# A change to a kernel

A Trainium2 kernel in Tile. Each change is traced through the code before it is run; then its result is given, and at the end why.

## The inputs

From the reference program:

~~~python
D_MODEL = 1024
BATCH = 1
SEQ = 256
DEPTH = 2
GRID_W = 64
CTX_LEN = 256
HEAD_DIM = 64
ROPE_THETA = 10000.0
A_HEADS = 6
A_KV_HEADS = 2
B_CH = 256
CONV_W = 31
C_HEADS = 6
C_KV_HEADS = 2
WINDOW = 128
BLOCK = 128
A_Q = A_HEADS * HEAD_DIM
A_KV = A_KV_HEADS * HEAD_DIM
C_Q = C_HEADS * HEAD_DIM
C_KV = C_KV_HEADS * HEAD_DIM
D_MIX = A_Q + B_CH + C_Q
D_IN = A_Q + 2 * A_KV + 2 * B_CH + C_Q + 2 * C_KV
N_GROUPS = 4
EXPERTS_PER_GROUP = 8
N_EXPERTS = N_GROUPS * EXPERTS_PER_GROUP
TOP_K = 2
D_EXPERT = 512
MOE_CHUNK = 256
N_MOD = 6
EPS = 1e-6
ATTN_SCALE = HEAD_DIM ** -0.5
kernel_name = "hymba_diffusion_hybrid_hmoe"
_drawn_inputs = setup_inputs
def setup_inputs(seed: int = 0) -> dict:
    key = jax.random.key(seed)
    ks = jax.random.split(key, 32)
    f32 = jnp.float32
    def nrm(k, shape, scale):
        return jax.random.normal(k, shape, f32) * scale
    D = D_MODEL
    return {
        "x": nrm(ks[0], (BATCH, SEQ, D), 1.0),
        "c": nrm(ks[1], (BATCH, D), 1.0),
        "ctx": nrm(ks[2], (BATCH, CTX_LEN, D), 1.0),
        "c_ctx": nrm(ks[3], (D,), 1.0),
        "norm1_g": 1.0 + nrm(ks[4], (DEPTH, D), 0.05),
        "norm2_g": 1.0 + nrm(ks[5], (DEPTH, D), 0.05),
        "w_mod": nrm(ks[6], (DEPTH, D, N_MOD * D), 0.5 * D ** -0.5),
        "b_mod": nrm(ks[7], (DEPTH, N_MOD * D), 0.02),
        "w_in": nrm(ks[8], (DEPTH, D, D_IN), D ** -0.5),
        "q_norm_g": 1.0 + nrm(ks[9], (DEPTH, HEAD_DIM), 0.05),
        "k_norm_g": 1.0 + nrm(ks[10], (DEPTH, HEAD_DIM), 0.05),
        "conv_w": nrm(ks[11], (DEPTH, CONV_W, 1, B_CH), CONV_W ** -0.5),
        "conv_b": nrm(ks[12], (DEPTH, B_CH), 0.02),
        "conv_ln_g": 1.0 + nrm(ks[13], (DEPTH, B_CH), 0.05),
        "conv_ln_b": nrm(ks[14], (DEPTH, B_CH), 0.02),
        "sink": nrm(ks[15], (DEPTH, C_HEADS), 0.5),
        "w_out": nrm(ks[16], (DEPTH, D_MIX, D), D_MIX ** -0.5),
        "w_group": nrm(ks[17], (DEPTH, D, N_GROUPS), D ** -0.5),
        "b_group": nrm(ks[18], (DEPTH, N_GROUPS), 0.01),
        "w_expert": nrm(ks[19], (DEPTH, D, N_EXPERTS), D ** -0.5),
        "b_expert": nrm(ks[20], (DEPTH, N_EXPERTS), 0.01),
        "w_gate": nrm(ks[21], (DEPTH, N_EXPERTS, D, D_EXPERT), D ** -0.5),
        "w_up": nrm(ks[22], (DEPTH, N_EXPERTS, D, D_EXPERT), D ** -0.5),
        "w_down": nrm(ks[23], (DEPTH, N_EXPERTS, D_EXPERT, D), D_EXPERT ** -0.5),
        "final_g": 1.0 + nrm(ks[24], (D,), 0.05),
    }
def setup_inputs(seed=0):
    import zlib
    import numpy as np
    out = dict(_drawn_inputs(seed))
    spreads = {}
    factors = {'norm1_g': 4.501,
     'q_norm_g': 8.0,
     'k_norm_g': 8.0,
     'conv_b': 7.155,
     'conv_ln_g': 4.529,
     'conv_ln_b': 8.0,
     'sink': 8.0,
     'b_group': 5.672,
     'b_expert': 5.447}
    for name, (base, spread) in spreads.items():
        noise = np.random.default_rng([zlib.crc32(name.encode()), seed]).standard_normal(out[name].shape)
        drawn = base * np.exp(spread * noise) if base else spread * noise
        out[name] = __import__('jax').numpy.asarray(drawn.astype(out[name].dtype))
    for name, factor in factors.items():
        out[name] = (out[name] * factor).astype(out[name].dtype)
    return out
~~~

## The kernel

This version passes the check below. Parts that the changes do not touch are left out, as marked.

~~~python
from contextlib import ExitStack
import numpy as np
import concourse.bass as bass
import concourse.tile as tile
from concourse import mybir
from concourse.bass import ds
from concourse._compat import with_exitstack
F32 = mybir.dt.float32
F32R = mybir.dt.float32r
BF = mybir.dt.bfloat16
I32 = mybir.dt.int32
AF = mybir.ActivationFunctionType
# ... lines 13 to 16 left out
D = 1024
KC = D // 128
# ... lines 19 to 30 left out
def trunk(ctx: ExitStack, tc: tile.TileContext, t_in, rope, out, cfg):
    nc = tc.nc
    pe, ve, sc, gp, sp = nc.tensor, nc.vector, nc.scalar, nc.gpsimd, nc.sync
# ... lines 34 to 37 left out
    sm = ctx.enter_context(tc.tile_pool(name="sm", bufs=2))
    rt = ctx.enter_context(tc.tile_pool(name="rt", bufs=1))
    k4 = ctx.enter_context(tc.tile_pool(name="k4", bufs=cfg["k4"]))
    k2 = {t: ctx.enter_context(tc.tile_pool(name="k2" + t, bufs=n)) for t, n in cfg["k2"].items() if t != "a"}
# ... lines 42 to 46 left out
    def K2(name, shape=(128, 512), dt=F32, tag="t"):
        t = k2[tag].tile([shape[0], 256 if tag == "m" else 512], dt, tag="k2" + tag, name=name)
        n = int(np.prod(shape[1:]))
        t = t[:, :n]
        if len(shape) == 3:
            t = t.rearrange("p (a b) -> p a b", a=shape[1])
        elif len(shape) == 4:
            t = t.rearrange("p (a b c) -> p a b c", a=shape[1], b=shape[2])
        return t
# ... lines 56 to 60 left out
    def slot(name):
        turn[0] += 1
        return ring.tile([128, 2048], F32, tag=f"ring{turn[0] % cfg['ring']}", name=name)
# ... lines 64 to 78 left out
    def load_rows_two(srcs, name):
        vs = [slot(name).rearrange("p (k f) -> p k f", f=512) for _ in srcs]
# ... lines 81 to 84 left out
    def load_two(srcs, name):
        vs = [slot(name).rearrange("p (k f) -> p k f", f=512) for _ in srcs]
# ... lines 87 to 147 left out
    for i in range(4):
# ... lines 149 to 151 left out
        xtok.append(t)
# ... lines 153 to 176 left out
    def sqrt_table(after):
        sc.activation(sm.tile([128, 1], F32, name="warm"), after[:, 0:1], AF.Sqrt, scale=0.0)
    csil = K2("csil", (16, 128))
    sc.activation(csil, vec0, AF.Silu)
    sqrt_table(ident)
    pv = P1("pv0")
    pe.transpose(pv[:, 0:16], csil, ident[:16, :16])
    scT = per.tile([128, KC, 32], F32, name="scT")
# ... lines 185 to 190 left out
    xT = per.tile([128, KC, 512], F32, name="xT")
    ssq0 = per.tile([128, 4], F32, name="ssq0")
    for i in range(4):
        scr = K4("sqs")
        sc.activation(scr, xtok[i], AF.Square, accum_out=ssq0[:, i:i + 1])
        pt = P2("xt")
        for k in range(KC):
# ... lines 198 to 213 left out
    mod = [per.tile([128, 6, KC, 2], F32, name=f"mod{l}") for l in range(DEPTH)]
    amod = [per.tile([128, 2, KC, 2], F32, name=f"amod{l}") for l in range(DEPTH)]
    pick = ident.rearrange("p (q r) -> p q r", r=32)[:, :, 0:2]
    def mod_load(l, m, c0, nc, load=load_k):
        f = 128 * nc
        nr = (1024 if load is load_k4 else 2048) // f * 128
        ws = [load(wmod_d[l][nr * a:nr * a + nr, 1024 * m + 128 * c0:1024 * m + 128 * c0 + f], "wm") for a in range(D // nr)]
        b = max(nc // 4, 1)
        n, nq = 128 * b, nc // b
        def compute(two=False, eng=gp, between=None, p=None):
# ... lines 224 to 226 left out
            for k in range(KC * nq // 4):
                for q in range(4):
                    kq = k + q // nq * 4
                    c = q % nq * n
                    pe.matmul(p[0][32 * q:32 * q + 32], scT[:, kq, :], ws[128 * kq // nr][:, kq % (nr // 128), c:c + n],
                              start=k == 0, stop=k == KC * nq // 4 - 1)
# ... lines 233 to 257 left out
    def fill(two=False):
        if todo:
            f = mod_load(*todo.pop(0), 0, 8)
            with tc.high_priority(offset=-cfg["fpri"]):
                f(two)
    def finish_mods(l, m):
        while todo and todo[0] <= (l, m):
            fill()
# ... lines 266 to 280 left out
    def modulate(l, r):
# ... lines 282 to 287 left out
        def mul(k):
            if k % 2 == 0:
                hs.append(K4("hT", (128, 2, 512), F32R))
                ls.append(K4("hL", (128, 2, 512), F32R))
# ... lines 292 to 300 left out
        def shift(k):
            t = ts.pop(k)
# ... lines 303 to 314 left out
    class Splits:
        def __init__(self, w, n, chunks=range(KC), ahead=2, tag="w"):
            self.w, self.n, self.todo, self.made, self.tag = w, n, list(chunks), [], tag
            for _ in range(ahead):
                self.more()
        def more(self):
            if self.todo:
                self.made.append(split_w(self.w(self.todo.pop(0)), self.n, "w", self.tag))
        def next(self):
            self.more()
            return self.made.pop(0)
    def cfg_eng(key):
        pool = cfg.get(key, "v")
# ... lines 328 to 367 left out
    def layer(l):
        last = l == DEPTH - 1
        NT = 2 if last else 4
        N = 128 * NT
# ... lines 372 to 376 left out
        wr = rt.tile([128, KC, 64], F32, name="wr")
# ... lines 378 to 384 left out
        def load_kv(j):
            if j % 2 == 0:
                wkv.append(slot("wkv").rearrange("p (k f) -> p k f", f=512))
# ... lines 388 to 391 left out
        def load_u(j):
            wu.append(load_k4(w[256 * j:256 * j + 256, 640:1152], "wU"))
        first = []
        if l > 0:
            early = mod_load(*todo.pop(0), 0, 8)
# ... lines 397 to 406 left out
        k2["a"] = conv_pools.enter_context(tc.tile_pool(name=f"k2a{l}", bufs=cfg["k2"]["a"]))
# ... lines 408 to 411 left out
        def gate(m, pa, pb):
            sg = K2("sg")
            sc.activation(sg[:, :N], pb, AF.Sigmoid)
            ve.tensor_tensor(gpad[:, m, :NS, PAD:PAD + SEQ], pa.rearrange("p (s t) -> p s t", t=SEQ),
                             sg[:, :N].rearrange("p (s t) -> p s t", t=SEQ), op=OP.mult)
# ... lines 417 to 424 left out
        def product_u(pu, k, parts):
            for b in range(2):
                for n, (ww, hh) in enumerate(passes(k, *parts)):
                    pe.matmul(pu[:, b], ww[:, 128 * b:128 * b + 128], hh(k, 0, N), start=k == 0 and n == 0,
                              stop=k == KC - 1 and n == 2)
        if l > 0:
            h_mul(0)
            h_scale(0)
            ws = Splits(wKV, 512)
            trans.close()
            with tc.high_priority(offset=-cfg["fpri"]):
# ... lines 436 to 438 left out
        pk = [P1("pkv") for _ in range(4)]
        muls = list(range(l, KC))
        def mul_to(k):
            while muls and muls[0] <= k:
                h_mul(muls.pop(0))
        cf = cfg["fill"][l]
        cv = cfg["cv"][l]
        def product_kv(k, wh, wl, tiles=range(4)):
            for i in tiles:
                for n, (ww, hh) in enumerate(passes(k, wh, wl)):
                    pe.matmul(pk[i], hh(k, 128 * i, 128), ww, start=k == 0 and n == 0, stop=k == KC - 1 and n == 2)
            if l > 0 and k in cf[0]:
                fill(True)
        order = ExitStack()
        if l == 0:
# ... lines 454 to 473 left out
            for k in range(0, KC, 2):
# ... lines 475 to 477 left out
                if k + 2 < KC:
# ... lines 479 to 487 left out
        else:
            for k in range(KC):
                if k + 1 < KC:
# ... lines 491 to 493 left out
                product_kv(k, *ws.next())
# ... lines 495 to 501 left out
        for i in range(4):
# ... lines 503 to 506 left out
            kns.append(kn)
        todo_steps = []
        ca = K4("ca", (128, 2, 512))
        def tap(m, t):
            a = ca[:, m, :N].rearrange("p (s t) -> p s t", t=SEQ)
# ... lines 512 to 522 left out
        def between(k):
            n = phase[0]
            with tc.manual_schedule(engines={ET.DVE}):
                for _ in range(cfg["st"][l][n][k]):
                    if todo_steps:
                        todo_steps.pop(0)()
                conv(cv[n][k])
            if k in cf[1 + n]:
                fill(n == 2)
        def project_q(g):
            if g == 0:
                t2 = [P2("pq") for _ in range(NS)]
# ... lines 535 to 538 left out
            ws = Splits(wQ, 384)
            for k in range(KC):
                wh, wl = ws.next()
                for i in range(NT):
                    for n, (ww, hh) in enumerate(passes(k, wh, wl)):
                        pe.matmul(pq[i], hh(k, 128 * i, 128), ww, start=k == 0 and n == 0, stop=k == KC - 1 and n == 2)
                between(k)
            return pq
        kH = [K4("kH", (128, 2, 512), F32R) for _ in range(2)]
        kL = [K4("kL", (128, 2, 512), F32R) for _ in range(2)]
# ... lines 549 to 572 left out
        dsts = [[K4("qT", (128, 2, 512), F32R) for _ in range(3)] for _ in range(2)]
# ... lines 574 to 597 left out
        def gated_unit():
            if l == 0:
                pu = P2("pu")
                parts = [split_u(k, 1) for k in range(2)]
                for k in range(KC):
                    if k + 2 < KC:
                        parts.append(split_u(k + 2, 1))
# ... lines 605 to 608 left out
            ws = Splits(load_1024(w[:, 640:1152], "wU"), 512)
            pu = P2("pu")
            pu = [pu[:, o // 2, N * (o % 2):N * (o % 2) + N] for o in range(4)]
            for k in range(KC):
                wh, wl = ws.next()
                for o in range(4):
                    for n, (ww, hh) in enumerate(passes(k, wh, wl)):
                        pe.matmul(pu[o], ww[:, 128 * o:128 * o + 128], hh(k, 0, N), start=k == 0 and n == 0 and o % 2 == 0,
                                  stop=k == KC - 1 and n == 2 and o % 2 == 1)
# ... lines 618 to 620 left out
        def first_queries():
            pqs.append(project_q(0))
            for i in range(NT):
                qn = K2("qn", (128, 6, 64))
                sc.copy(qn, heads_of(pqs[0][i]))
                q0.append(qn)
            todo_steps.extend([query_rstd] + [lambda i=i: query_tile(0, i, phase[0] == 2) for i in range(NT)])
        todo_steps += [key_rstd] + [lambda i=i: key_tile(i, phase[0] == 2) for i in range(4)]
        for f in (gated_unit, first_queries) if cfg["u1"][l] else (first_queries, gated_unit):
            f()
            phase[0] += 1
        pqs.append(project_q(1))
# ... lines 633 to 635 left out
        def conv_norm():
            p = P1("cm")
            for m in range(2):
                pe.matmul(p[:, :N], onesc, ca[:, m, :N], start=m == 0, stop=m == 1)
            sq2 = K2("csq")
            for m in range(2):
                ve.tensor_tensor(ca[:, m, :N], ca[:, m, :N], p[:, :N], op=OP.subtract)
            q = K2("csq1")
            sc.activation(sq2[:, :N], ca[:, 0, :N], AF.Square)
            sc.activation(q[:, :N], ca[:, 1, :N], AF.Square)
            ve.tensor_tensor(sq2[:, :N], sq2[:, :N], q[:, :N], op=OP.add)
            sums.append(sq2)
            r = rstd(sum_squares(NT, "css"), NT, 256, f"cn{NT}")
            pr = P1("cr")
            row_bcast(pr, r, NT)
            for m in range(2):
                ve.tensor_tensor(ca[:, m, :N], ca[:, m, :N], pr[:, :N], op=OP.mult)
                y = K2("cy")
                sc.activation(y[:, :N], ca[:, m, :N], AF.Silu, bias=vb[:, 8 + 2 * l + m:9 + 2 * l + m],
                              scale=vb[:, 4 + 2 * l + m:5 + 2 * l + m])
                sc.copy(cH[:, m, :N], y[:, :N])
                ve.tensor_tensor(cL[:, m, :N], y[:, :N], cH[:, m, :N].bitcast(F32), op=OP.subtract)
            sqrt_table(y)
# ... lines 659 to 725 left out
        for g in range(2):
            for j in range(3):
                for i in range(2 if last else 3):
                    unit(g, j, i)
                    if later:
                        later.pop(0)()
                    n += 1
                    if n in cf[4]:
                        fill()
        conv_norm()
        conv_pools.close()
        def mixed(c):
            if c in (3, 4):
                return cH[:, c - 3, :N], cL[:, c - 3, :N]
            g, j = c // 5, c % 5
            return qT[g](j, 0, N), qT[g](3 + j, 0, N)
        def chunked(a):
            return a.rearrange("t (a p k) -> t a k p", a=2, k=4)
        def bcast_row(m, s, name, of=lambda a: a):
            t = K4(name)
            p = P2(name)
            for k in range(KC):
# ... lines 748 to 752 left out
        def router_bias():
            p = P1("pcb")
            for k in range(KC):
                pe.matmul(p[0:2, :64], mod[l][:, 3, k, :], wr[:, k, :], start=k == 0, stop=k == KC - 1)
# ... lines 757 to 768 left out
        def load_wo(oh):
            t = [slot("wo").rearrange("p (c f) -> p c f", f=512) for _ in range(2)]
# ... lines 771 to 788 left out
        def residual(o, po):
# ... lines 790 to 792 left out
            q = sq_[o] = square(o, N)
            if 0 < o < KC - 2:
                gp.tensor_tensor(sq_[0][:, :N], sq_[0][:, :N], q[:, :N], op=OP.add)
            if o % 2 == 0:
                uT.append(K4("uT", (128, 2, 512)))
# ... lines 798 to 800 left out
        def logits(k):
            for hf in range(2):
                pe.matmul(pl[64 * hf:64 * hf + 64, :nn], wrA[hf % NS][:, k, :], xT[:, k, nn * hf:nn * hf + nn],
                          start=k == 0, stop=k == KC - 1)
# ... lines 805 to 807 left out
        def gate_up(m, a, e, pr):
            return (wgate_d, wup_d)[m][l, 2 * pr + e][512 * a:512 * a + 512].rearrange("(p k) f -> p k f", k=4)
        def down(a, e, pr):
            return wdown_d[l, 2 * pr + e][256 * a:256 * a + 256].rearrange("(k p) d -> p k d", p=128)
        def down_half(h, e, pr):
            return wdown_d[l, 2 * pr + e][:, 512 * h:512 * h + 512].rearrange("(k p) d -> p k d", p=128)
        keys = [(p, m, a, e) for p in range(2) for m in range(3) for a in range(2) for e in range(2)]
        def weights_of(pr, m, a, e):
            return down(a, e, pr) if m == 2 else gate_up(m, a, e, pr)
        def preload():
            key = keys.pop(0)
            pre[key] = load_rows(weights_of(*key), "wp")
        def preload_k4():
            key = keys.pop(0)
# ... lines 822 to 824 left out
            for b in range(2):
                v = K4("wp", (128, n, src.shape[2]))
                sp.dma_start(v, src[:, n * b:n * b + n])
                t.append(v)
            pre[key] = t
        if cfg["xs"]:
            key = keys.pop(cfg["xk"])
# ... lines 832 to 835 left out
        late_mod = mod_load(*todo.pop(0), 0, 8) if todo else None
        for _ in range(cfg["ring"]):
            preload()
        def first_half(cs):
            for c in cs:
                w = split_w(wo[0](c), 512, "w")
                for o in range(4):
                    product(pp2[o // 2][:, o % 2, :N], o, c, w)
        first_half(order[:6])
        cb = router_bias()
        po_ = [P1("pwo") for _ in range(4)]
        for i in range(cfg["wo1"]):
            w = split_w(wo[1](order[i]), 512, "w")
            for o in range(4):
                product(po_[o][:, :N], o, order[i], w)
        first_half(order[6:])
        late = {}
        for c in order[cfg["wo1"]:]:
# ... lines 854 to 860 left out
        for s in range(NS):
            t = K2("wrA", (128, KC, 64))
            gp.tensor_tensor(t, wr, amod[l][:, 1, :, s, None].to_broadcast([128, KC, 64]), op=OP.mult)
            wrA.append(t)
        Brow = []
        for c in order[cfg["wo1"]:4]:
            for o in range(4):
                product(po_[o][:, :N], o, c, late[c])
        for i in range(4):
            residual(i, pp2[i // 2][:, i % 2])
        Brow.append(bcast_row(3, 0, "Brow", chunked))
        pl = P2("pl")[:, 0]
        for o in range(4):
# ... lines 874 to 876 left out
            for i in range(4):
                product(po_[o][:, :N], o, order[4 + i], late[order[4 + i]])
            if o == 0 and NS > 1:
                Brow.append(bcast_row(3, 1, "Brow", chunked))
# ... lines 881 to 895 left out
        hH = [K4("hH", (128, 1024), F32R) for _ in range(NT)]
        hL = [K4("hL", (128, 1024), F32R) for _ in range(NT)]
        def tokens(t):
            p = P2("ht")
            for k in range(KC):
# ... lines 901 to 908 left out
            (ve if t in cfg["hv"] else gp).tensor_tensor(hL[t], h, hH[t].bitcast(F32), op=OP.subtract)
# ... lines 910 to 914 left out
        for _ in range(2):
# ... lines 916 to 920 left out
        tmp = [K2("rt", (128, 4, 4, 32)) for _ in range(2)]
# ... lines 922 to 933 left out
        def own_rows():
            for t in range(2):
                xo.append(K4("xo"))
                p = P2("xot")
                for k in range(KC):
# ... lines 939 to 964 left out
        for _ in range(cfg["pre"][l] - 2):
            preload_k4()
        if last:
            for i in range(cfg["prex"]):
                key = keys.pop(0)
# ... lines 970 to 984 left out
        def keep_warm(n):
            if n:
                p = P1("warm")
                for _ in range(n):
                    pe.matmul(p, identr, hH[0][:, 0:512], start=True, stop=True)
        keep_warm(cfg["kw"][l][0])
# ... lines 991 to 998 left out
        keep_warm(cfg["kw"][l][1])
        def expert_weights():
# ... lines 1001 to 1018 left out
            ve.tensor_tensor(wt, wt, s2, op=OP.add)
            whl = rt.tile([128, 4, 32, 2], F32R, name="whl")[:, :NT]
            ve.tensor_copy(whl[:, :, :, 0], wt)
            ve.tensor_tensor(whl[:, :, :, 1], wt, whl[:, :, :, 0].bitcast(F32), op=OP.subtract)
            cnt = rt.tile([32, 1], F32, name="cnt")
            ve.tensor_copy(cnt, pp[:32, 128:129])
            ppt = P1("ppt")
            for t in range(NT):
                pe.transpose(ppt[:32, 128 * t:128 * t + 128], pos[:, t, :], ident)
            posT = K2("posT", (32, 512), F32R)
            sc.copy(posT[:, :N], ppt[:32, :N])
            return wt, whl, cnt, posT
        def row_adders(YH, YL, oht, new=P1):
            def d_major(o):
                pc = new("pc")
                pe.matmul(pc, YH[:, 128 * o:128 * o + 128], oht, start=True, stop=False)
                pe.matmul(pc, YL[:, 128 * o:128 * o + 128], oht, start=False, stop=True)
                for s in range(2):
                    sl = slice(256 * s, 256 * s + 256)
                    ve.scalar_tensor_tensor(xT[:, o, sl], pc[:, sl], mod[l][:, 5, o, s:s + 1], xT[:, o, sl],
                                            op0=OP.mult, op1=OP.add)
            def t_major(t, hf):
                pc = new("pc")
                o_, sl = oht[:, 128 * t:128 * t + 128], slice(512 * hf, 512 * hf + 512)
                pe.matmul(pc, o_, YH[:, sl], start=True, stop=False)
                pe.matmul(pc, o_, YL[:, sl], start=False, stop=True)
                ve.tensor_tensor(xo[t][:, sl], xo[t][:, sl], pc, op=OP.add)
            if last:
                return [lambda t=t, hf=hf: t_major(t, hf) for hf in range(2) for t in range(2)]
            return [lambda o=o: d_major(o) for o in range(KC)]
        def y_tiles():
            return K4("YH", (128, 1024), F32R), K4("YL", (128, 1024), F32R), K4("Yg") if last else None
        def split_y(py, h, rows, tiles):
            YH, YL, y = tiles
            sl = slice(512 * h, 512 * h + 512)
            py = py[:rows]
            if last:
                ve.tensor_tensor(y[:rows, sl], py, g2r[:rows, sl], op=OP.mult)
                py = y[:rows, sl]
            sc.copy(YH[:rows, sl], py)
            ve.tensor_tensor(YL[:rows, sl], py, YH[:rows, sl].bitcast(F32), op=OP.subtract)
        def quad(qd):
            OH = K4("OH", (128, 4, 4, 64), F32R)
            xg = [K4("xg", (128, KC, 128)) for e in range(2)]
            ws = sm.tile([128, 2], F32, name="ws")
            cur = {}
            def onehot():
                n = NT // 2 if qd == 0 else NT
                for t in range(0, NT, n):
                    ve.tensor_tensor(OH[:, t:t + n], pos[:, t:t + n, 4 * qd:4 * qd + 4, None].to_broadcast([128, n, 4, 64]),
                                     i64[:, None, None, :].to_broadcast([128, n, 4, 64]), op=OP.is_equal)
            def gather(k):
                if k % 2 == 0:
                    cur["p"] = P1("pg")
                p = cur["p"]
                dst = p[:, 256 * (k % 2):256 * (k % 2) + 256]
                for t in range(NT):
                    rhs = OH[:, t].rearrange("p e s -> p (e s)")
                    pe.matmul(dst, hH[t][:, 128 * k:128 * k + 128], rhs, start=t == 0, stop=False)
                    pe.matmul(dst, hL[t][:, 128 * k:128 * k + 128], rhs, start=False, stop=t == NT - 1)
                if k % 2:
                    v = p.rearrange("p (b e s) -> p b e s", b=2, e=2)
                    for e in range(2):
                        sc.copy(xg[e][:, k - 1:k + 1, :], v[:, :, e])
            def weights():
                pw = P1("pw")
                for e in range(2):
                    for t in range(NT):
                        pe.matmul(pw[:, 4 * e:4 * e + 4], OH[:, t, 2 * e:2 * e + 2].rearrange("p e s -> p (e s)"),
                                  whl[:, t, 4 * qd + 2 * e:4 * qd + 2 * e + 2].rearrange("p e s -> p (e s)"),
                                  start=t == 0, stop=t == NT - 1)
                w8 = sm.tile([128, 2, 2, 2], F32, name="w8")
                for e in range(2):
                    ve.tensor_tensor(w8[:, e], pw[:, 4 * e:4 * e + 4].rearrange("p (a b) -> p a b", b=2),
                                     half[:, :, None].to_broadcast([128, 2, 2]), op=OP.mult)
                ve.tensor_reduce(ws, w8.rearrange("p e a b -> p e (a b)"), axis=AX.X, op=OP.add)
            return (xg, ws), [onehot, weights] + [lambda k=k: gather(k) for k in range(KC)]
        def weight(m, a, e, pr):
            t = pre.pop((pr, m, a, e), None) or load_rows(weights_of(pr, m, a, e), "we")
            if not isinstance(t, list):
# ... lines 1099 to 1105 stand in the diff
                    w_ = (load_rows_two([weights_of(pr, m, a, e) for e in range(2)], "we") if final else
                          [weight(m, a, e, pr) for e in range(2)])
                    for k in range(4 * a, 4 * a + 4):
# ... lines 1109 to 1132 stand in the diff
                pb = P1("pb")
                se = sm.tile([32, 2, 64], F32R, name="se")
                gp.tensor_copy(se, ident[:32, 2 * pr:2 * pr + 2, None].to_broadcast([32, 2, 64]))
                pe.matmul(pb[:, :N], se.rearrange("p a b -> p (a b)"), posT[:, :N], start=True, stop=True)
                ve.tensor_scalar(oht[:, :N], pb[:, :N], slotid, None, op0=OP.is_equal)
            def products(py, wd, fs):
                for f in fs:
# ... lines 1140 to 1147 stand in the diff
                    py = P2("py")[:, 0]
                    wd = load_rows_two([down_half(h, e, pr) for e in range(2)], "we")
                    products(py, wd, range(2))
                    if h == 1:
                        finish(0, tiles, oht[:, :N], py)
                    products(py, wd, range(2, 4))
                    if h == 0 or not last:
                        split_y(py, h, 128, tiles)
                finish(1, tiles, oht[:, :N], py)
                return []
            py = P2("py")
            for a in range(2):
                wd = [weight(2, a, e, pr) for e in range(2)]
                for f in range(2 * a, 2 * a + 2):
                    for h in range(2):
# ... lines 1163 to 1169 stand in the diff
        def overflow():
            nbl = rt.tile([32, 1], F32, name="nbl")
            full = rt.tile([32, 8], F32, name="full")
            ve.tensor_tensor(full, cnt.to_broadcast([32, 8]), thr, op=OP.is_gt)
            ve.tensor_reduce(nbl, full, axis=AX.X, op=OP.add)
            pe_ = P1("pends")
            pe.matmul(pe_[:, :32], nbl.to_broadcast([32, 128]), upto, start=True, stop=True)
            ends = rt.tile([128, 32], F32, name="ends")
            ve.tensor_copy(ends, pe_[:, :32])
            before = K2("before").rearrange("p (b e) -> p b e", e=32)
            eb = ends[:, None, :].to_broadcast([128, 16, 32])
            ve.tensor_tensor(before, eb, i16[:, :, None].to_broadcast([128, 16, 32]), op=OP.is_le)
            tab = rt.tile([128, 17], F32, name="tab")
            ve.tensor_reduce(tab[:, :16], before, axis=AX.X, op=OP.add)
            ve.tensor_copy(tab[:, 16:17], ends[:, 31:32])
            ve.tensor_tensor(before, before, eb, op=OP.mult)
            off = rt.tile([128, 16], F32, name="off")
            ve.tensor_reduce(off, before, axis=AX.X, op=OP.max)
            ve.tensor_tensor(off, i16, off, op=OP.subtract)
            ve.tensor_scalar(off, off, 1.0, float(CAP), op0=OP.add, op1=OP.mult)
            tabi = rt.tile([128, 17], I32, name="tabi")
            ve.tensor_scalar(tabi, tab, 31.0, None, op0=OP.min)
            return tabi, off
        def overflow_blocks(tabi, off):
            nblk = nc.values_load(tabi[0:1, 16:17], min_val=0, max_val=16)
            sb = {n: K2(n, s, d, "w" if s == (128, 512) else "t") for n, s, d in (
                ("bOH", (128, 4, 64), F32R), ("boht", (64, 512), F32R), ("bx", (128, KC, 64), F32),
                ("bsil", (128, 512), F32), ("bact", (128, 512), F32), ("bactT", (128, 512), F32))}
            sb["y"] = y_tiles()
            sb["w"] = [K4("bw", (128, 2, 512)) for _ in range(2)]
            sb["p"] = [P1("bp") for _ in range(2)]
            sb["p2"] = P2("bp2")
            with tc.If(nblk > 0):
                with tc.For_i(0, nblk, 1) as i:
                    e = nc.values_load(tabi[0:1, ds(i, 1)], min_val=0, max_val=NE - 1)
                    block(i, e, off, sb)
        def block(i, e, off, sb):
            pc = rt.tile([128, 4], F32, name="bpos")[:, :NT]
            ve.tensor_copy(pc[:, :, None], pos[:, :, ds(e, 1)])
            oc = rt.tile([128, 1], F32, name="boff")
            ve.tensor_copy(oc, off[:, ds(i, 1)])
            ve.tensor_scalar(pc, pc, oc, None, op0=OP.subtract)
            wc = rt.tile([128, 4], F32, name="bw")[:, :NT]
            ve.tensor_copy(wc[:, :, None], wt[:, :, ds(e, 1)])
            OHx = sb["bOH"]
            ve.tensor_tensor(OHx[:, :NT], pc[:, :, None].to_broadcast([128, NT, 64]),
                             i64[:, None, :].to_broadcast([128, NT, 64]), op=OP.is_equal)
            OHf = OHx.bitcast(F32)
            p = sb["p"][0]
            for k in range(KC):
                for t in range(NT):
                    dst = p[:, 64 * k:64 * k + 64]
                    pe.matmul(dst, hH[t][:, 128 * k:128 * k + 128], OHx[:, t], start=t == 0, stop=False)
                    pe.matmul(dst, hL[t][:, 128 * k:128 * k + 128], OHx[:, t], start=False, stop=t == NT - 1)
            xg = sb["bx"]
            ve.tensor_copy(xg.rearrange("p k s -> p (k s)"), p)
            p = sb["p"][1]
            for t in range(NT):
                pe.transpose(p[:64, 128 * t:128 * t + 128], OHf[:, t], ident)
            oht = sb["boht"]
            sc.copy(oht[:, :N], p[:64, :N])
            p = sb["p"][0]
            for t in range(NT):
                pe.matmul(p[:64, 0:1], OHf[:, t], wc[:, t:t + 1], start=t == 0, stop=t == NT - 1)
            ws = rt.tile([64, 1], F32, name="bws")
            ve.tensor_copy(ws, p[:64, 0:1])
            p = sb["p2"]
            for m, src in enumerate((wgate_d, wup_d)):
                for k2_ in range(4):
                    w_ = sb["w"][k2_ % 2]
                    rows = src[l, ds(e, 1), 512 * (k2_ // 2):512 * (k2_ // 2) + 512, :].rearrange("o (p k) f -> p (o k) f", k=4)
                    gp.dma_start(w_, rows[:, 2 * (k2_ % 2):2 * (k2_ % 2) + 2])
                    for b in range(2):
                        k = 2 * k2_ + b
                        pe.matmul(p[:64, m, :], xg[:, k, :], w_[:, b, :], start=k == 0, stop=k == KC - 1)
            sil, act, actT = sb["bsil"], sb["bact"], sb["bactT"]
            sc.activation(sil[:64], p[:64, 0], AF.Silu)
            ve.scalar_tensor_tensor(act[:64], p[:64, 1], ws, sil[:64], op0=OP.mult, op1=OP.mult)
            pt = sb["p"][1]
            for f in range(4):
                pe.transpose(pt[:, 64 * f:64 * f + 64], act[:64, 128 * f:128 * f + 128], ident[:64, :64])
            sc.copy(actT[:, :256], pt[:, :256])
            for f in range(4):
                w_ = sb["w"][f % 2]
                gp.dma_start(w_, wdown_d[l, ds(e, 1), 128 * f:128 * f + 128, :].rearrange("o p (h d) -> p (o h) d", h=2))
                for h in range(2):
                    pe.matmul(p[:64, h, :], actT[:, 64 * f:64 * f + 64], w_[:, h, :], start=f == 0, stop=f == 3)
            for h in range(2):
                split_y(p[:, h], h, 64, sb["y"])
            YH, YL = sb["y"][:2]
            turn = [0]
            def new(name):
                turn[0] ^= 1
# ... lines 1263 to 1277 stand in the diff
                adders = row_adders(YH, YL, oht)
                for o in range(4 * h, 4 * h + 4):
                    adders[o]()
                    q = sq_[o] = square(o, N)
                    if o in (1, 2, 3):
                        gp.tensor_tensor(sq_[0], sq_[0], q, op=OP.add)
                if h == 1:
                    p = P1("ss1")
                    for i, o in enumerate((0, 4, 5, 6, 7)):
                        sum_tokens(p, sq_[o], NT, i == 0, i == 4)
                    ss1.append(p[:, :NT])
                return
            if h == 0:
                adders = row_adders(YH, YL, oht)
                for t in range(2):
                    adders[t]()
                    sc.activation(scr[t][:, 0:512], xo[t][:, 0:512], AF.Square, accum_out=ssf[:, t, 0:1])
                    gp.tensor_tensor(xo[t][:, 0:512], xo[t][:, 0:512], fg[:, 0:512], op=OP.mult)
                return
            for q in range(2):
                sl = slice(512 + 256 * q, 768 + 256 * q)
                ve.tensor_tensor(Yg[:, sl], py[:, 256 * q:256 * q + 256], g2r[:, sl], op=OP.mult)
            for q in range(2):
                sl = slice(512 + 256 * q, 768 + 256 * q)
                for t in range(2):
                    pc = P1("pc")
                    pe.matmul(pc[:, :256], oht[:, 128 * t:128 * t + 128].bitcast(F32), Yg[:, sl], start=True, stop=True)
                    ve.tensor_tensor(xo[t][:, sl], xo[t][:, sl], pc[:, :256], op=OP.add)
                    sc.activation(scr[t][:, sl], xo[t][:, sl], AF.Square, accum_out=ssf[:, t, q + 1:q + 2])
            ss = sm.tile([128, 2], F32, name="ssfin")
            ve.tensor_reduce(ss, ssf, axis=AX.X, op=OP.add)
            r = rstd(ss, 2, D, "fin")
            for t in range(2):
                sl = slice(512, 1024)
                ve.scalar_tensor_tensor(scr[t][:, sl], xo[t][:, sl], r[:, t:t + 1], fg[:, sl], op0=OP.mult, op1=OP.mult)
# ... lines 1313 to 1321 stand in the diff
            nxt, steps = quad(qd + 1) if qd < 7 and (qd or cfg["n0"]) else (None, [])
            for e in range(2):
                if qd == 0 and e == 1 and not cfg["n0"]:
                    nxt, steps = quad(1)
# ... lines 1326 to 1345 stand in the diff
            if qd == 5:
                for f in adders:
                    f()
                adders = []
                overflow_blocks(*table[0])
    for l in range(DEPTH):
        layer(l)
_INS = ["x", "c", "ctx", "c_ctx", "norm1_g", "norm2_g", "w_mod", "b_mod", "w_in", "q_norm_g", "k_norm_g", "conv_w",
        "conv_b", "conv_ln_g", "conv_ln_b", "sink", "w_out", "w_group", "b_group", "w_expert", "b_expert", "w_gate",
        "w_up", "w_down", "final_g"]
_CFG = {"g0": 6, "hv": (3,), "fpri": 1000, "kw": ((12, 6), (6, 4)), "prex": 2, "ff": (3, 2), "n0": 0, "wo1": 2,
        "pre": (3, 4), "ring": 8, "k4": 18, "k2": {"w": 6, "t": 7, "m": 1, "a": 2}, "tls": 1, "ha": (), "xs": 1,
        "xk": 23, "u1": (1, 0),
        "cv": (((0, 0, 0, 0, 0, 0, 0, 0), (2, 2, 2, 2, 2, 2, 2, 2), (2, 2, 2, 2, 2, 2, 2, 2)), ((0, 0, 0, 0, 0, 0, 0, 0), (0, 0, 0, 0, 0, 0, 0, 0), (4, 4, 4, 4, 4, 4, 4, 4))),
        "st": (((0, 0, 0, 0, 1, 0, 0, 0), (1, 0, 1, 0, 1, 0, 1, 0), (0, 2, 0, 1, 1, 1, 1, 0)), ((0, 1, 0, 1, 0, 0, 1, 0), (0, 1, 2, 0, 1, 1, 1, 0), (0, 0, 0, 0, 0, 0, 0, 0))),
        "fill": (((), (7,), (2,), (2, 6), (2,)), ((), (0,), (2, 7), (2,), ())), "wl": "vvvvvg"}
def _rope_table():
    n_freq = HD // 4
    t = np.arange(SEQ)
    inv = (10000.0 ** (-np.arange(n_freq, dtype=np.float32) / n_freq)).astype(np.float32)
    ang = np.stack([(t // 64).astype(np.float32)[:, None] * inv, (t % 64).astype(np.float32)[:, None] * inv], 1)
    cos, sin = np.cos(ang), np.sin(ang)
    tab = np.stack([np.stack([cos, cos], 2), np.stack([-sin, sin], 2)], 0).reshape(2, 2, 128, 64)
    return np.ascontiguousarray(tab.transpose(2, 0, 1, 3)).astype(np.float32)
def build(shapes, cfg=None):
    import concourse.bacc as bacc
    nc = bacc.Bacc("TRN2", target_bir_lowering=False, num_devices=1)
    t_in = [nc.dram_tensor(f"in_{n}_dram", shapes[n], F32, kind="ExternalInput").ap() for n in _INS]
    rope = nc.dram_tensor("in_rope_dram", (128, 2, 2, 64), F32, kind="ExternalInput").ap()
    out = nc.dram_tensor("out_0_dram", (1, SEQ, D), F32, kind="ExternalOutput").ap()
    with tile.TileContext(nc, schedule_with_timeline_sim=bool((cfg or _CFG).get("tls"))) as tc:
        trunk(tc, t_in, rope, out, cfg or _CFG)
    return nc
def kernel(**inputs):
    from concourse.bass_utils import run_bass_kernel_spmd
    arrays = {f"in_{n}_dram": np.ascontiguousarray(inputs[n]) for n in _INS}
    nc = build({n: arrays[f"in_{n}_dram"].shape for n in _INS})
    arrays["in_rope_dram"] = _rope_table()
    r = run_bass_kernel_spmd(nc, [arrays], core_ids=[0])
    return r.results[0]["out_0_dram"]
~~~

## The check

Each version is built for the chip and then run in the instruction-level simulator with its race detector on. The run must end, and the outputs must be finite and agree with the reference within bounds. A version can fail by a data race, a semaphore race, a deadlock, NaN or inf, wrong values, a read of memory that it has not written, or a refusal by the build. The simulator fills memory that was never written with NaN and refuses most reads of bytes that still belong to an earlier tile. Tile gives a tile its slot at its first write; tiles of one tag take their slots in the order in which the code first writes them, while other ready work may be reordered; a deadlock over slots is found when the kernel is built. The race detector takes semaphore waits and drains, with what follows from them, as order. Queue order serves between TensorE's matmuls and transposes, except in the row-tile case below; on another engine it does not order a compute instruction's write after an earlier compute instruction's read, whatever the distance. It also counts as data races, when nothing orders them, two engines on one PSUM bank and 32-partition quadrant, reads included; two matmuls from different row tiles of one tiling mode into one bank and quadrant; and two Pool instructions in which different Q7 cores both read or both write the same 16 partitions, the cores being counted from each operand's start partition. A wait on an engine's compute instruction covers its earlier compute instructions. Most reads of SBUF or PSUM bytes last written under another tensor's name are refused, padding included.

## Change 1, to the kernel above

~~~diff
--- before.py
+++ after.py
@@ -1099,7 +1099,7 @@
                 return lambda k: t[:, k]
             n = 1 if m == 2 else 2
             return lambda k: t[k // n][:, k % n]
-        def pair(pr, xg, ws, fill, final, finish):
+        def pair(pr, xg, ws, burst, final, finish):
             p = P2("pgu")
             for m in range(2):
                 for a in range(2):
@@ -1109,24 +1109,21 @@
                         for e in range(2):
                             pe.matmul(p[64 * e:64 * e + 64, m, :], xg[:, k, 64 * e:64 * e + 64], w_[e](k % 4),
                                       start=k == 0, stop=k == KC - 1)
-                        if k % 2:
-                            if not final or m == 0:
-                                fill()
-            sil = K2("sil", tag="w")
-            sc.activation(sil, p[:, 0], AF.Silu)
-            if final:
-                sqrt_table(sil)
+                if m == 0:
+                    sil = K2("sil", tag="w")
+                    sc.activation(sil, p[:, 0], AF.Silu)
+                    if final:
+                        sqrt_table(sil)
+                    burst(0)
             act = K2("act", tag="w")
             ve.scalar_tensor_tensor(act, p[:, 1], ws, sil, op0=OP.mult, op1=OP.mult)
-            for _ in range(cfg["ff"][0] if final else 2):
-                fill()
+            burst(1)
             pt = P1("pat")
             for f in range(4):
                 pe.transpose(pt[:, 128 * f:128 * f + 128], act[:, 128 * f:128 * f + 128], ident)
             actT = K2("actT", tag="w")
             sc.copy(actT, pt)
-            for _ in range(cfg["ff"][1] if final else 1):
-                fill()
+            burst(2)
             tiles = y_tiles()
             oht = K2("oht", (128, 512), F32R)
             def slots():
@@ -1140,8 +1137,6 @@
                     for e in range(2):
                         pe.matmul(py[64 * e:64 * e + 64, :], actT[:, 128 * f + 64 * e:128 * f + 64 * e + 64],
                                   wd[e](f), start=f == 0, stop=f == 3)
-                    if f % 2:
-                        fill()
             if final:
                 slots()
                 for h in range(2):
@@ -1163,7 +1158,8 @@
                         for e in range(2):
                             pe.matmul(py[64 * e:64 * e + 64, h], actT[:, 128 * f + 64 * e:128 * f + 64 * e + 64],
                                       wd[e](f % 2)[:, 512 * h:512 * h + 512], start=f == 0, stop=f == 3)
-                    fill()
+                if a == 0:
+                    burst(3)
             for h in range(2):
                 split_y(py[:, h], h, 128, tiles)
             return [slots] + row_adders(tiles[0], tiles[1], oht[:, :N])
@@ -1263,15 +1259,13 @@
                 return sb["p"][turn[0]]
             for f in row_adders(YH[:64], YL[:64], oht[:, :N], new):
                 f()
-        (cur, steps), queue, table = quad(0), [], []
+        (cur, steps), table = quad(0), []
         onehot, weights = steps[:2]
         gathers = steps[2:]
-        ng = cfg["g0"]
-        for f in [onehot] + gathers[:ng]:
+        for f in [onehot] + gathers:
             f()
         wt, whl, cnt, posT = expert_weights()
         rorder.close()
-        queue += [lambda a=a: [f() for f in gathers[a:a + 2]] for a in range(ng, KC, 2)] + [weights]
         def finish(h, tiles, oht, py):
             YH, YL, Yg = tiles
             if not last:
@@ -1313,9 +1307,6 @@
                 sc.activation(scr[t][:, 0:512], xo[t][:, 0:512], AF.Identity, scale=r[:, t:t + 1])
                 for sl in (slice(0, 512), slice(512, 1024)):
                     sp.dma_start(out[0, 128 * t:128 * t + 128, sl], scr[t][:, sl])
-        def step():
-            if queue:
-                queue.pop(0)()
         man = lambda: tc.manual_schedule(engines={ET.PE, ET.DVE, ET.Activation})
         adders = []
         for qd in range(8):
@@ -1326,20 +1317,24 @@
                 if not last and qd == 7 and e == 1:
                     trans.enter_context(tc.manual_schedule(engines={ET.PE, ET.DVE, ET.Activation, ET.Pool}))
                 with man():
-                    n = len(steps) // 2 if qd else cfg["n0"]
+                    n = 6 if qd else 0
                     mine, steps = (steps[:n], steps[n:]) if e == 0 else (steps, [])
+                    if qd == 0 and e == 0:
+                        mine = [weights]
+                    at = [adders[:4], mine[:6], adders[4:6], adders[6:]]
+                    at[3] += mine[6:]
                     if qd == 0 and e == 1:
-                        mine = mine + [lambda: table.append(overflow())]
-                    queue += adders[:5] + mine[:2] + adders[5:7] + mine[2:4] + adders[7:] + mine[4:]
+                        at[2].append(lambda: table.append(overflow()))
+                    def burst(i):
+                        for f in at[i]:
+                            f()
                     final = qd == 7 and e == 1
                     if final and last:
                         fg = K4("fg")
                         bcast_load(fg, fg_d, D)
                         scr = [K4("fs") for _ in range(2)]
                         ssf = sm.tile([128, 2, 3], F32, name="ssf")
-                    adders = pair(2 * qd + e, cur[0][e], cur[1][:, e:e + 1], step, final, finish)
-                    while queue:
-                        step()
+                    adders = pair(2 * qd + e, cur[0][e], cur[1][:, e:e + 1], burst, final, finish)
             cur = nxt
             if qd == 1:
                 extra.close()
~~~

### Trace

1. Hunks in order.
 - `pair` takes `burst` in place of `fill`.
 - Gate/up loop: the per-`k` fills go. The SiLU moves inside `if m == 0`, reading `p[:, 0]` while `m == 1` is still to come, with `sqrt_table(sil)` if final. `burst(0)` follows. After `act` comes `burst(1)`, and after `actT` comes `burst(2)`. Tags "w" (`sil`, `act`, `actT`) and the P2 tile `pgu` are touched.
 - `products`: the fill is removed (final path only).
 - Non-final down loop: the fill per `f` becomes `burst(3)` at `a == 0`.
 - Setup: `queue` is gone. All eight gathers run before `expert_weights()`, and the queued `weights` goes too.
 - `step` is removed.
 - Driver: `n = 6`, `mine = [weights]` for the first pair, the lists `at[0..3]`, and the drain `while queue: step()` is deleted.

2. SiLU at `m == 0`. `p = P2("pgu")` is indexed `p[64 * e:64 * e + 64, m, :]` with 512 fp32 per `m`, so `m` selects one 2 KiB bank. After the `m == 0` trip, `p[:, 0]` has had its k = 7 matmul with `stop=k == KC - 1`. Does ScalarE then collide with the `m == 1` matmuls? They write the other bank, and the Trainium skill's PSUM page limits the collision to one bank × quadrant. The access to `p[:, 0]` waits on the PE through Tile. This closes.

3. Tag "w" order: `sil`, then `act`, then `actT`, as before. `sil` is now held across `burst(0)` and the second half of the gate/up matmuls. What else takes tag "w" in between? `burst(0)` holds `adders[:4]`: `slots` (K2 default tag "t" for `oht`, an sm tile `se`) and adders (P1 "pc"). No "w" tile is first written there, so six slots suffice for these three. Closed.

4. Early gathers. `gather(k)` reads `hH`, `hL` and `OH`, and writes `xg`. `onehot` runs first in `[onehot] + gathers`, and six gathers ran at that point already. Gathers 6 and 7 read the same `hH[t]`, other columns, from tiles written whole before. `xg[e][:, 6:8]` is therefore written before pair 0. Closed.

5. What became of `weights` of quad 0? It cannot run before `expert_weights()`, since it reads `whl`. Formerly the queue was `[gathers 6-7, weights]`, and the gate/up loop called `fill()` at k = 1, 3, 5, 7 for each `m`. The second fill therefore wrote `ws`, long before `act`. In the new driver, for qd = 0 and e = 0, `mine = [weights]` and `adders = []`. By hand: `at[0] = []`, `at[1] = mine[:6] = [weights]`, `at[2] = []`, `at[3] = []`.

6. Pair 0 in code order:
 - 8 k-steps for `m == 0`, then SiLU, `burst(0)` (empty);
 - 8 k-steps for `m == 1`;
 - `ve.scalar_tensor_tensor(act, p[:, 1], ws, sil, op0=OP.mult, op1=OP.mult)`;
 - `burst(1)`, which runs `weights()`, ending in `ve.tensor_reduce(ws, w8.rearrange(...), axis=AX.X, op=OP.add)`.

 Here `ws` is `cur[1][:, e:e + 1]`, that is, column 0 of `sm.tile([128, 2], F32, name="ws")` created in `quad(0)`. Does any other line write it first? Within `quad`, only the `tensor_reduce` in `weights` writes `ws`. The setup runs `onehot` and the gathers only. `weights` appears nowhere else: `onehot, weights = steps[:2]`, then the driver line.

7. Could the scheduler put the reduce ahead of the read? Tile takes dependencies in code order, so the read of `ws` precedes the reduce as a write after a read. `man()` also holds DVE in written order, and both instructions are on DVE. So the pointer scalar is read before its tile has any first write. Its bytes are unwritten or, where the slot was used before, another tile's. This happens in layer 0 and again in layer 1, in the first pair of each.

8. Other quads. For qd = 1, e = 0 the steps of quad 2 are ten: onehot, weights, g0 to g7. `n = 6` gives onehot, weights, g0 to g3 in `at[1]`. For e = 1, g4 to g7 land in `at[1]`. Quad 2's `ws` is thus written during quad 1, a whole pair before its reader. For qd = 0, e = 1, `quad(1)` gives ten steps: six in `at[1]` and four through `at[3] += mine[6:]`, both run by a non-final pair. `overflow` is in `at[2]`, so `table[0]` exists at qd = 5. Only pair 0 of each layer is out of order.

9. The final pair. Does `burst(3)` run there? The call stands in the non-final loop, and the final branch ends in `return []` before it. The drain that would have caught the rest is deleted. For layer 0, the previous pair returns `[slots] + row_adders`, nine entries: slots, o0 to o7. Then `at[0]` = slots, o0, o1, o2; `at[2]` = o3, o4; `at[3]` = o5, o6, o7, never called. Experts 28 and 29 lose their addition into `xT[:, 5:8]`. In the last layer there are five entries (slots and four t_major), so `at[0]` takes four, `at[2]` one, and nothing is lost.

10. Slots of k4. The next `xg` and `OH` are first written while the previous `YH` and `YL` still wait for adders. The old queue order `adders[:5] + mine[:2] + adders[5:7] + mine[2:4] + adders[7:]` likewise wrote both before the last adder. The new order releases `YH` and `YL` in `burst(3)`, before `split_y` writes the pair's own. No cycle shows in the printed lines; the K4 helper itself is left out, so the full total cannot be formed.

11. Weighing. Two faults stand. The dropped adders of layer 0 (step 9) would give finite wrong values, seen only at the output. The read of `ws` ahead of its only writer (steps 5 to 7) is certain on every schedule and comes in the very first pair, much earlier. The forecast is a refused read of `ws` as memory not yet written under that tile. The builder's own reaction to a tile read before its first write is the remaining uncertainty on the kind of failure.

Verdict before the run: it reads memory that it has not written, or goes out of bounds (chance of passing: 2 in 100).

### Result

The version read memory that it had not written, or went out of bounds.

~~~text
RuntimeError: Attempt to read data for sbuf tensor ws_3394 (id: 520) accessed memory that's uninitialized
~~~

## Trying a fix

Steps 5 to 7 found it: `ws_3394` is quad 0's `ws`, read by `act` before `weights` in `burst(1)`. A repair can run `weights` in `burst(0)`, after `whl` exists. Step 9's uncalled `at[3]` needs `burst(3)` in the final branch, before `finish` squares `xT`.

~~~diff
--- before.py
+++ after.py
@@ -1139,4 +1139,5 @@
                                   wd[e](f), start=f == 0, stop=f == 3)
             if final:
+                burst(3)
                 slots()
                 for h in range(2):
@@ -1320,7 +1321,7 @@
                     n = 6 if qd else 0
                     mine, steps = (steps[:n], steps[n:]) if e == 0 else (steps, [])
+                    at = [adders[:4], mine[:6], adders[4:6], adders[6:]]
                     if qd == 0 and e == 0:
-                        mine = [weights]
-                    at = [adders[:4], mine[:6], adders[4:6], adders[6:]]
+                        at[0].append(weights)
                     at[3] += mine[6:]
                     if qd == 0 and e == 1:
~~~

In pair 0 `weights` now writes `ws` between the two gate/up halves, ahead of `act`. In layer 0's final pair o5 to o7 run before `slots()` and both `finish` calls, freeing the previous `YH`, `YL` and `oht` before new ones are written. `pw` is read out at once, so it adds little PSUM pressure. The left-out pool sizes remain the risk, a moderate one. Chance of passing: 85 in 100.

The patched version passed the check.

The run confirms that the repaired build passes, not what either hunk does alone; it was not run on a chip. It cures the fault. `weights` leaves the burst after `act` for the one between the gate/up halves, and layer 0's last three adders, which change 1 left uncalled in the final pair, run together before the final `slots()`. The printed lines show no further place to mend.

## Why change 1 failed

The deciding rule is the check's own: most reads of memory that nothing has written are refused, and `act`'s read of `ws` is one of them. Before the change the queue protected the line: after the lambda for gathers 6 and 7, `weights` ran at the second `fill()`, k = 3 of `m == 0`. A chip would be harmed too: by the code, `act` would be multiplied by whatever bytes `ws` held. That was not run.

The trace in hindsight. The forecast was right. Steps 5 to 7 decided it.

Step 10 is false for the last layer. "likewise wrote both before the last adder": `pair` returned five entries there, so the old `adders[:5]` ran all of them before `mine`. "releases `YH` and `YL` in `burst(3)`": with five entries `adders[6:]` is empty, and the last adder is in `adders[4:6]`, run by `burst(2)`. Step 10 also leans on the left-out K4 helper; reaching the simulator settles that the build found no slot cycle in the failing version.

The second fault, step 9, recounts correctly: o5, o6 and o7 of layer 0 are dropped. Its effect was never shown by a run of its own. The patched version lacks it, since its final branch calls `burst(3)` before `slots()`.

To carry over. When queued steps are regrouped into fixed bursts, find for each step the first line that reads what it writes, and check that its burst is called earlier, above all in the first trip, where no previous trip has done the work. Check also that each branch calls every burst that can hold a step.
